# Initialisation of the sum-of-squares buffer for the first RMS norm, whose columns are filled by the Scalar and Vector engines

A Trainium2 kernel in raw Bass, reviewed for correctness before it was run.

## The reference

~~~python
import math
import jax, jax.numpy as jnp
from jax import lax
import numpy as np
D_MODEL = 1024
BATCH = 1
SEQ = 256
DEPTH = 1
DEC_BATCH = 8
DEC_SEQ = 1
PAST_LEN = 2048
PAGE_SIZE = 128
D_MIX = D_MODEL
CONV_CH = D_MIX // 2
CONV_WIDTH = 31
GDN_HEADS = 4
GDN_DK = 128
GDN_DV = 128
GDN_QK = GDN_HEADS * GDN_DK
GDN_V = GDN_HEADS * GDN_DV
QKV_CH = 2 * GDN_QK + GDN_V
SHORT_CONV = 4
GDN_CHUNK = 64
N_MEM = 256
X_HEADS = 4
X_HEAD_DIM = D_MODEL // X_HEADS
N_EXPERTS = 32
TOP_K = 4
D_EXPERT = D_MODEL
SWIGLU_LIMIT = 7.0
SWIGLU_ALPHA = 1.702
NORM_EPS = 1e-6
OFF_QKV = 2 * CONV_CH
OFF_Z = OFF_QKV + QKV_CH
OFF_A = OFF_Z + GDN_V
OFF_B = OFF_A + GDN_HEADS
P_IN = OFF_B + GDN_HEADS
kernel_name = 'hymba_conformer_gdn_moe_step'
def rmsnorm(x, g):
    xf = x.astype(jnp.float32)
    y = xf * lax.rsqrt(jnp.mean(xf * xf, axis=-1, keepdims=True) + NORM_EPS)
    return (y * g.astype(jnp.float32)).astype(x.dtype)
def layernorm(x, g, b):
    xf = x.astype(jnp.float32)
    mu = jnp.mean(xf, axis=-1, keepdims=True)
    var = jnp.mean(jnp.square(xf - mu), axis=-1, keepdims=True)
    y = (xf - mu) * lax.rsqrt(var + NORM_EPS) * g.astype(jnp.float32) + b.astype(jnp.float32)
    return y.astype(x.dtype)
def l2norm(x):
    return x * lax.rsqrt(jnp.sum(x * x, axis=-1, keepdims=True) + NORM_EPS)
def causal_depthwise(xh, w):
    return lax.conv_general_dilated(xh, w[:, None, :].astype(xh.dtype), (1,), 'VALID',
                                    dimension_numbers=('NWC', 'WIO', 'NWC'),
                                    feature_group_count=xh.shape[-1])
def conformer_mixer(u_glu, hist, w_dw, b_dw, ln_g, ln_b):
    glu = u_glu[..., :CONV_CH] * jax.nn.sigmoid(u_glu[..., CONV_CH:])
    xh = jnp.concatenate([hist.astype(glu.dtype), glu], axis=1)
    c = causal_depthwise(xh, w_dw) + b_dw.astype(glu.dtype)
    c = layernorm(c, ln_g, ln_b)
    return jax.nn.silu(c), xh[:, -(CONV_WIDTH - 1):]
def gdn_inputs(u, hist, w_sc, a_log, dt_bias):
    n, t, _ = u.shape
    xh = jnp.concatenate([hist.astype(u.dtype), u[..., OFF_QKV:OFF_Z]], axis=1)
    qkv = jax.nn.silu(causal_depthwise(xh, w_sc)).astype(jnp.float32)
    q = l2norm(qkv[..., :GDN_QK].reshape(n, t, GDN_HEADS, GDN_DK)) * (GDN_DK ** -0.5)
    k = l2norm(qkv[..., GDN_QK:2 * GDN_QK].reshape(n, t, GDN_HEADS, GDN_DK))
    v = qkv[..., 2 * GDN_QK:].reshape(n, t, GDN_HEADS, GDN_DV)
    a = u[..., OFF_A:OFF_B].astype(jnp.float32)
    b = u[..., OFF_B:P_IN].astype(jnp.float32)
    g = -jnp.exp(a_log.astype(jnp.float32)) * jax.nn.softplus(a + dt_bias.astype(jnp.float32))
    beta = jax.nn.sigmoid(b)
    return q, k, v, g, beta, xh[:, -(SHORT_CONV - 1):]
def gdn_chunked(q, k, v, g, beta, s0):
    n, t, h, _ = q.shape
    dv = v.shape[-1]
    nc = t // GDN_CHUNK
    def chunks(a):
        a = a.reshape((n, nc, GDN_CHUNK, h) + a.shape[3:])
        return jnp.moveaxis(jnp.moveaxis(a, 1, 0), 3, 2)
    qc, kc, vc = chunks(q), chunks(k), chunks(v)
    gc = jnp.cumsum(chunks(g), axis=-1)
    bc = chunks(beta)
    causal = jnp.tril(jnp.ones((GDN_CHUNK, GDN_CHUNK), dtype=bool))
    strict = jnp.tril(jnp.ones((GDN_CHUNK, GDN_CHUNK), dtype=bool), k=-1)
    diff = gc[..., :, None] - gc[..., None, :]
    decay = jnp.where(causal, jnp.exp(jnp.where(causal, diff, 0.0)), 0.0)
    k_beta = kc * bc[..., None]
    v_beta = vc * bc[..., None]
    lower = jnp.where(strict, jnp.einsum('...ik,...jk->...ij', k_beta, kc) * decay, 0.0)
    eye = jnp.eye(GDN_CHUNK, dtype=jnp.float32)
    t_inv = lax.linalg.triangular_solve(eye + lower, jnp.broadcast_to(eye, lower.shape),
                                        left_side=True, lower=True, unit_diagonal=True)
    u = t_inv @ v_beta
    w = t_inv @ (k_beta * jnp.exp(gc)[..., None])
    intra = jnp.where(causal, jnp.einsum('...ik,...jk->...ij', qc, kc) * decay, 0.0)
    def step(s, inp):
        q_c, k_c, u_c, w_c, g_c, a_c = inp
        v_new = u_c - w_c @ s
        o = (q_c * jnp.exp(g_c)[..., None]) @ s + a_c @ v_new
        g_last = g_c[..., -1:]
        s = s * jnp.exp(g_last)[..., None] + jnp.einsum(
            'nhck,nhcv->nhkv', k_c * jnp.exp(g_last - g_c)[..., None], v_new)
        return s, o
    s_fin, o = lax.scan(step, s0, (qc, kc, u, w, gc, intra))
    o = jnp.moveaxis(jnp.moveaxis(o, 2, 3), 0, 1).reshape(n, t, h, dv)
    return o, s_fin
def gdn_recurrent(q, k, v, g, beta, s0):
    def step(s, inp):
        q_t, k_t, v_t, g_t, b_t = inp
        s = s * jnp.exp(g_t)[..., None, None]
        v_t = (v_t - jnp.einsum('nhkv,nhk->nhv', s, k_t)) * b_t[..., None]
        s = s + jnp.einsum('nhk,nhv->nhkv', k_t, v_t)
        return s, jnp.einsum('nhkv,nhk->nhv', s, q_t)
    xs = tuple(jnp.moveaxis(a, 1, 0) for a in (q, k, v, g, beta))
    s_fin, o = lax.scan(step, s0, xs)
    return jnp.moveaxis(o, 0, 1), s_fin
def memory_kv(mem, g_mem, w_mk, w_mv):
    n = mem.shape[0]
    m = rmsnorm(mem, g_mem)
    mk = (m @ w_mk).reshape(n, N_MEM, X_HEADS, X_HEAD_DIM)
    mv = (m @ w_mv).reshape(n, N_MEM, X_HEADS, X_HEAD_DIM)
    return mk, mv
def cross_attn(h, mem_k, mem_v, w_q, w_o):
    n, t, _ = h.shape
    q = (h @ w_q).reshape(n, t, X_HEADS, X_HEAD_DIM)
    s = jnp.einsum('bthd,bmhd->bhtm', q, mem_k.astype(q.dtype)).astype(jnp.float32) * (X_HEAD_DIM ** -0.5)
    p = jax.nn.softmax(s, axis=-1).astype(h.dtype)
    o = jnp.einsum('bhtm,bmhd->bthd', p, mem_v.astype(h.dtype)).reshape(n, t, X_HEADS * X_HEAD_DIM)
    return (o @ w_o).astype(h.dtype)
def moe(h, w_r, b_r, w_gu, b_gu, w_dn, b_dn):
    n, t, d = h.shape
    ht = h.reshape(n * t, d)
    logits = (ht @ w_r + b_r).astype(jnp.float32)
    top_val, top_idx = lax.top_k(logits, TOP_K)
    gate = jax.nn.softmax(top_val, axis=-1)
    dense_gate = jnp.einsum('mk,mke->me', gate, jax.nn.one_hot(top_idx, N_EXPERTS, dtype=jnp.float32))
    out = jnp.zeros((n * t, d), jnp.float32)
    for e in range(N_EXPERTS):
        gu = ht @ w_gu[e] + b_gu[e]
        x_glu = jnp.minimum(gu[:, :D_EXPERT], SWIGLU_LIMIT)
        x_lin = jnp.clip(gu[:, D_EXPERT:], -SWIGLU_LIMIT, SWIGLU_LIMIT)
        act = x_glu * jax.nn.sigmoid(SWIGLU_ALPHA * x_glu) * (x_lin + 1.0)
        out = out + dense_gate[:, e:e + 1] * (act @ w_dn[e] + b_dn[e]).astype(jnp.float32)
    return out.reshape(n, t, d).astype(h.dtype)
def decoder_layer(x, mem_k, mem_v, conv_hist, sc_hist, s0, p, chunked):
    n, t, _ = x.shape
    h = rmsnorm(x, p['g_mix'])
    u = h @ p['w_in']
    conv_out, conv_new = conformer_mixer(u[..., :OFF_QKV] + p['b_glu'], conv_hist,
                                         p['w_dw'], p['b_dw'], p['ln_g'], p['ln_b'])
    q, k, v, g, beta, sc_new = gdn_inputs(u, sc_hist, p['w_sc'], p['a_log'], p['dt_bias'])
    if chunked:
        o, s_new = gdn_chunked(q, k, v, g, beta, s0)
    else:
        o, s_new = gdn_recurrent(q, k, v, g, beta, s0)
    z = u[..., OFF_Z:OFF_A].reshape(n, t, GDN_HEADS, GDN_DV).astype(jnp.float32)
    o = rmsnorm(o, p['g_onorm']) * jax.nn.silu(z)
    mixed = jnp.concatenate([conv_out, o.reshape(n, t, GDN_V).astype(x.dtype)], axis=-1) @ p['w_out']
    x = x + mixed
    x = x + cross_attn(rmsnorm(x, p['g_xattn']), mem_k, mem_v, p['w_xq'], p['w_xo'])
    x = x + moe(rmsnorm(x, p['g_moe']), p['w_router'], p['b_router'], p['w_gu'], p['b_gu'],
                p['w_dn'], p['b_dn'])
    return x, conv_new, sc_new, s_new
def setup_inputs(seed: int = 0) -> dict:
    key = jax.random.key(seed)
    ks = iter(jax.random.split(key, 48))
    def nrm(shape, scale):
        return scale * jax.random.normal(next(ks), shape, jnp.float32)
    def gain(shape):
        return 1.0 + nrm(shape, 0.02)
    a_log = jnp.log(jax.random.uniform(next(ks), (DEPTH, GDN_HEADS), jnp.float32, 1.0, 16.0))
    dt = jnp.exp(jax.random.uniform(next(ks), (DEPTH, GDN_HEADS), jnp.float32,
                                    math.log(1e-3), math.log(1e-1)))
    dt_bias = dt + jnp.log(-jnp.expm1(-dt))
    return {
        'x_prompt': nrm((BATCH, SEQ, D_MODEL), 1.0),
        'mem_prompt': nrm((BATCH, N_MEM, D_MODEL), 1.0),
        'x_sample': nrm((DEC_BATCH, DEC_SEQ, D_MODEL), 1.0),
        'state_conformer_conv': nrm((DEPTH, DEC_BATCH, CONV_WIDTH - 1, CONV_CH), 0.5),
        'state_gdn_conv': nrm((DEPTH, DEC_BATCH, SHORT_CONV - 1, QKV_CH), 1.0),
        'state_gdn': nrm((DEPTH, DEC_BATCH, GDN_HEADS, GDN_DK, GDN_DV), 0.2),
        'cache_mem_k': nrm((DEPTH, DEC_BATCH, N_MEM, X_HEADS, X_HEAD_DIM), 1.0),
        'cache_mem_v': nrm((DEPTH, DEC_BATCH, N_MEM, X_HEADS, X_HEAD_DIM), 1.0),
        'w_in': nrm((DEPTH, D_MODEL, P_IN), D_MODEL ** -0.5),
        'b_glu': nrm((DEPTH, 2 * CONV_CH), 0.02),
        'w_dw': nrm((DEPTH, CONV_WIDTH, CONV_CH), CONV_WIDTH ** -0.5),
        'b_dw': nrm((DEPTH, CONV_CH), 0.02),
        'ln_g': gain((DEPTH, CONV_CH)),
        'ln_b': nrm((DEPTH, CONV_CH), 0.02),
        'w_sc': nrm((DEPTH, SHORT_CONV, QKV_CH), SHORT_CONV ** -0.5),
        'a_log': a_log,
        'dt_bias': dt_bias,
        'g_onorm': gain((DEPTH, GDN_DV)),
        'w_out': nrm((DEPTH, D_MIX, D_MODEL), D_MIX ** -0.5),
        'g_mix': gain((DEPTH, D_MODEL)),
        'g_xattn': gain((DEPTH, D_MODEL)),
        'g_mem': gain((DEPTH, D_MODEL)),
        'w_xq': nrm((DEPTH, D_MODEL, D_MODEL), D_MODEL ** -0.5),
        'w_mk': nrm((DEPTH, D_MODEL, D_MODEL), D_MODEL ** -0.5),
        'w_mv': nrm((DEPTH, D_MODEL, D_MODEL), D_MODEL ** -0.5),
        'w_xo': nrm((DEPTH, D_MODEL, D_MODEL), D_MODEL ** -0.5),
        'g_moe': gain((DEPTH, D_MODEL)),
        'w_router': nrm((DEPTH, D_MODEL, N_EXPERTS), D_MODEL ** -0.5),
        'b_router': nrm((DEPTH, N_EXPERTS), 0.01),
        'w_gu': nrm((DEPTH, N_EXPERTS, D_MODEL, 2 * D_EXPERT), D_MODEL ** -0.5),
        'b_gu': nrm((DEPTH, N_EXPERTS, 2 * D_EXPERT), 0.01),
        'w_dn': nrm((DEPTH, N_EXPERTS, D_EXPERT, D_MODEL), D_EXPERT ** -0.5),
        'b_dn': nrm((DEPTH, N_EXPERTS, D_MODEL), 0.01),
        'g_final': gain((D_MODEL,)),
    }
def reference(x_prompt, mem_prompt, x_sample, state_conformer_conv, state_gdn_conv, state_gdn,
              cache_mem_k, cache_mem_v, w_in, b_glu, w_dw, b_dw, ln_g, ln_b, w_sc, a_log, dt_bias,
              g_onorm, w_out, g_mix, g_xattn, g_mem, w_xq, w_mk, w_mv, w_xo, g_moe, w_router,
              b_router, w_gu, b_gu, w_dn, b_dn, g_final):
    yp, ys = x_prompt, x_sample
    nb = x_prompt.shape[0]
    pc, pg, ps, pk, pv, sc, sg, ss = [], [], [], [], [], [], [], []
    for l in range(DEPTH):
        p = {'w_in': w_in[l], 'b_glu': b_glu[l], 'w_dw': w_dw[l], 'b_dw': b_dw[l],
             'ln_g': ln_g[l], 'ln_b': ln_b[l], 'w_sc': w_sc[l], 'a_log': a_log[l],
             'dt_bias': dt_bias[l], 'g_onorm': g_onorm[l], 'w_out': w_out[l], 'g_mix': g_mix[l],
             'g_xattn': g_xattn[l], 'w_xq': w_xq[l], 'w_xo': w_xo[l], 'g_moe': g_moe[l],
             'w_router': w_router[l], 'b_router': b_router[l], 'w_gu': w_gu[l], 'b_gu': b_gu[l],
             'w_dn': w_dn[l], 'b_dn': b_dn[l]}
        mk, mv = memory_kv(mem_prompt, g_mem[l], w_mk[l], w_mv[l])
        yp, c_new, g_new, s_new = decoder_layer(
            yp, mk, mv,
            jnp.zeros((nb, CONV_WIDTH - 1, CONV_CH), yp.dtype),
            jnp.zeros((nb, SHORT_CONV - 1, QKV_CH), yp.dtype),
            jnp.zeros((nb, GDN_HEADS, GDN_DK, GDN_DV), jnp.float32),
            p, True)
        pc.append(c_new)
        pg.append(g_new)
        ps.append(s_new.astype(x_prompt.dtype))
        pk.append(mk)
        pv.append(mv)
        ys, c2, g2, s2 = decoder_layer(
            ys, cache_mem_k[l], cache_mem_v[l], state_conformer_conv[l], state_gdn_conv[l],
            state_gdn[l].astype(jnp.float32), p, False)
        sc.append(c2.astype(state_conformer_conv.dtype))
        sg.append(g2.astype(state_gdn_conv.dtype))
        ss.append(s2.astype(state_gdn.dtype))
    y_prompt = rmsnorm(yp, g_final)
    y_sample = rmsnorm(ys, g_final)
    return (y_prompt, y_sample, jnp.stack(pc), jnp.stack(pg), jnp.stack(ps), jnp.stack(pk),
            jnp.stack(pv), jnp.stack(sc), jnp.stack(sg), jnp.stack(ss))
_drawn_inputs = setup_inputs
def setup_inputs(seed=0):
    import zlib
    import numpy as np
    out = dict(_drawn_inputs(seed))
    spreads = {}
    factors = {'g_xattn': 7.455, 'g_mem': 2.748, 'b_gu': 8.0, 'b_dn': 8.0, 'g_final': 2.782}
    for name, (base, spread) in spreads.items():
        noise = np.random.default_rng([zlib.crc32(name.encode()), seed]).standard_normal(out[name].shape)
        drawn = base * np.exp(spread * noise) if base else spread * noise
        out[name] = __import__('jax').numpy.asarray(drawn.astype(out[name].dtype))
    for name, factor in factors.items():
        out[name] = (out[name] * factor).astype(out[name].dtype)
    return out
~~~

## The kernel before

This version failed with a data race:

~~~text
RaceCondition: Single-core race (core 0)
WRITE(small) without proper synchronization with prior op WRITE(small) which is DVE instruction #4, but this WRITE is only synchronized with DVE instructions through #0.
Prior Instruction I-3402 : DVE Memset out=[dt.float32@small_set+444:[[512, 128], [1, 3]]] mode=Const constant=1065353216  update:S[dve_step]++1
Current Instruction I-2906 : ACT Activation wait:S[x0_in]>=16 out=[dt.float32@region_m_set+3072:[[8192, 128], [1, 1024]], dt.float32@small_set+444:[[512, 128], [1, 1]]] in=[dt.float32@region_m_set:[[8192, 128], [1, 1024]], 0, 1, 0] func=ActivationFunctionType.Square  update:S[x_ss]++1
~~~

Parts that the change does not touch are left out, as marked.

~~~python
import math
from contextlib import ExitStack
import concourse.bass as bass
from concourse import mybir
ALU = mybir.AluOpType
ACT = mybir.ActivationFunctionType
AX = mybir.AxisListType
F32 = mybir.dt.float32
I32 = mybir.dt.int32
U32 = mybir.dt.uint32
P = 128
def pre_moe_jobs(levels, sample_groups):
    jobs = [("param", 0)] + [("xn_t", c) for c in range(8)] + [("x_t", c) for c in range(8)]
    jobs += [("param", 1), ("qkv", 0), ("short_hist",), ("ab",), ("qkv", 1), ("ab_t",)]
    jobs += [("qkv", f) for f in range(2, 4)] + [("conv_hist", j) for j in range(2)]
    jobs += [("qkv", f) for f in range(4, 12)]
    jobs += [("z", 0), ("decay_small",)]
    jobs += [("decay_row", 0), ("decay_row", 1), ("beta_row", 0), ("beta_row", 1)]
    jobs += [("l2", f) for f in (4, 5, 6, 7, 0, 1, 2, 3)] + [("z", 1), ("kk", 0), ("kk", 1)]
    jobs += [("inv_t", 0, 0), ("inv_t", 0, 1)]
    fill = [[("z", 2)], [("v_tok", 0), ("v_tok", 1)], [("z", 3)], [("k_tok", 0), ("k_tok", 1), ("qk", 0), ("qk", 1)]]
    fill += [[(n, i)] for i in range(4) for n in ("glu_b", "glu_a")]
# ... lines 23 to 51 left out
def bass_hymba_step(nc, a, outs):
# ... lines 53 to 56 left out
    TP = x_prompt.shape[1]
    TS = x_sample.shape[0]
    T = TP + TS
    D = x_prompt.shape[2]
    KT = D // P
    NT = TP // P
    H = st_gdn.shape[2]
    BH = TS * H
    E = w_gu.shape[1]
    TAPS = w_dw.shape[1]
    HC = TAPS - 1
    SC = w_sc.shape[1]
    HS = SC - 1
    QF = w_sc.shape[2] // P
    CF = w_dw.shape[2] // P
    NMEM = mem_prompt.shape[1]
    XH = cache_k.shape[3]
    XD = cache_k.shape[4]
    LEVELS = 7
    SLOTS = 64
    EPS = 1e-6
    SCATTER_BANKS = (7, 6, 0, 1)
    ADD_ORDER = [4 * (n % 2) + n // 2 for n in range(8)]
    GROUP = 4
    NG = BH // GROUP
    ROWS = [(0, 0, P), (1, P, P), (2, TP, TS)]
    with ExitStack() as ctx:
        def sb(name, shape, dt=F32):
            t = ctx.enter_context(nc.sbuf_tensor(name, shape, dt))
            return t[tuple(slice(None) for _ in shape)]
        sems = {}
        def sem(name):
            if name not in sems:
                sems[name] = ctx.enter_context(nc.semaphore(name))
            return sems[name]
        bank = [ctx.enter_context(nc.psum_tensor(f"bank{i}", [P, 512], F32)) for i in range(8)]
        JOB = {key: n for n, key in enumerate(pre_moe_jobs(LEVELS, NG))}
        N_PRE = len(JOB)
        TAIL = {("y_t", i): b for i, b in enumerate((2, 3, 4, 5, 7, 6))}
# ... lines 96 to 179 left out
        NKV = len(kv)
# ... lines 181 to 215 left out
        q_scratch = nc.dram_tensor("q_scratch", (TS, D), F32, kind="Internal").ap()
        PR = {}
# ... lines 218 to 222 left out
        PAR_ROWS = at
        DW_ROWS = TAPS * CF
# ... lines 225 to 250 left out
        smx = small[:, 440:444]
        x_ss = small[:, 444:447]
        x_rs = small[:, 448:451]
        m_ss = small[:, 452:454]
# ... lines 255 to 262 left out
        GROUPS = [("qkv", w_in, 1024), ("qkv", w_in, 1536), ("qkv", w_in, 2048), ("z", w_in, 2560),
# ... lines 264 to 266 left out
        LAST = [("qkv", 3), ("qkv", 7), ("qkv", 11), ("z", 3), ("glu_b", 3), ("glu_a", 3), ("mk", 1), ("mk", 3),
# ... lines 268 to 272 left out
        PIECES = 6
        NSLOT = 8
        UNROLL = 4
# ... lines 276 to 941 left out
        def _(act):
# ... lines 943 to 980 left out
            act.wait_ge(sem("x0_in"), 16)
            act.activation(xn_tok[:, 0, :], x_tok[:, 0, :], ACT.Square, accum_out=x_ss[:, 0:1]).then_inc(
                sem("x_ss"), 1)
            act.wait_ge(sem("const"), 1)
            act.wait_ge(sem("x_ss"), 3)
            link(act.activation(x_rs, x_ss, ACT.Ln, bias=eps_t[:, 0:1], scale=1.0 / D))
            act.activation(x_rs, x_rs, ACT.Exp, scale=-0.5).then_inc(sem("x_rs"), 1)
            act.wait_ge(sem("x_rs"), 1)
# ... lines 989 to 1048 left out
            z_copy(1)
            def glu_gate(i):
                wait_filled(act, "glu_b", i)
                if i >= 2:
                    wait_drained(act, "glu_a", i - 2)
                drained(act.activation(sig[:, i % 2, :], ps(("glu_b", i))[:, 0:T], ACT.Sigmoid,
                                       bias=pcol("b_glu", CF + i)), ("glu_b", i))
            order = sorted(JOB, key=JOB.get)
            for key in order[JOB[("inv_t", 0, 0)]:JOB[("w_neg",)]]:
                if key[0] == "inv_x":
                    lv, c = key[1:]
                    wait_filled(act, *key)
                    drained(act.copy(inv_x[c].rearrange("p h n -> p (h n)"), ps(key)[:, :]), key)
                elif key[0] == "glu_b":
                    glu_gate(key[1])
                elif key[0] == "z":
                    z_copy(key[1])
            for i in range(H):
                wait_drained(act, "z", i)
            wait_filled(act, "w_neg")
            drained(act.mul(w_neg.rearrange("p h n -> p (h n)"), ps(("w_neg",))[:, :], -1.0), ("w_neg",))
            for c in range(NT):
                wait_filled(act, "v_new", c)
                drained(act.copy(v_new[c].rearrange("p h n -> p (h n)"), ps(("v_new", c))[:, :]), ("v_new", c))
            for j in range(3):
                wait_filled(act, "tail_g", j)
                drained(act.copy(tail_g_rows[j], ps(("tail_g", j))[0:HS + TS, :]), ("tail_g", j))
            wait_filled(act, "tail_c")
            drained(act.copy(tail_rows[0:HC + TS, :], ps(("tail_c",))[0:HC + TS, :]), ("tail_c",))
            ln_exp_table()
            wait_filled(act, "s_decay")
            act.activation(s_eg, ps(("s_decay",))[:, 0:BH], ACT.Exp)
            drained(act.copy(s_beta, ps(("s_decay",))[:, BH:2 * BH]), ("s_decay",))
            for c in range(8):
                wait_filled(act, "mem_t", c)
                drained(act.mul(memT[:, c, :], ps(("mem_t", c))[:, 0:NMEM], pcol("mem", c)), ("mem_t", c))
            act.wait_ge(sem("mem_in"), 16)
            for t in range(2):
                link(act.activation(mkT[:, 4 * t:4 * t + 4, :].rearrange("p c n -> p (c n)"), mem_tok[:, t, :],
                                    ACT.Square, accum_out=m_ss[:, t:t + 1]))
            link(act.activation(m_rs, m_ss, ACT.Ln, bias=eps_t[:, 0:1], scale=1.0 / D))
            link(act.activation(m_rs, m_rs, ACT.Exp, scale=-0.5))
            for j in range(4):
                hf, t = divmod(j, 2)
                wait_filled(act, "mk", j)
                drained(act.mul(mk_tok[:, t, hf * 512:(hf + 1) * 512], ps(("mk", j))[:, :], m_rs[:, t:t + 1]),
                        ("mk", j))
            wait_drained(act, "s_read")
            for h in range(H):
                wait_drained(act, "o_t", 1)
                act.activation(mix[:, h, :], mix[:, H + h, :], ACT.Square).then_inc(sem("o_sq"), 1)
            for h in range(H):
                wait_filled(act, "o_norm", h)
                drained(act.activation(mix[:, h, :], ps(("o_norm", h))[:, 0:T], ACT.Ln, bias=eps_t[:, 0:1],
                                       scale=1.0 / P), ("o_norm", h))
            for h in range(H):
                wait_drained(act, "o_norm", h)
            act.activation(mix[:, 0:H, :], mix[:, 0:H, :], ACT.Exp, scale=-0.5).then_inc(sem("o_inv_root"), 1)
            def mv_copy(j):
                hf, t = divmod(j, 2)
                wait_filled(act, "mv", j)
                drained(act.mul(mv_tok[:, t, hf * 512:(hf + 1) * 512], ps(("mv", j))[:, :], m_rs[:, t:t + 1]),
                        ("mv", j))
            mv_copy(0)
            mv_copy(1)
            for j in range(4):
                wait_filled(act, "mk_t", j)
                drained(act.copy(mkT[:, 2 * j:2 * j + 2, :].rearrange("p a b -> p (a b)"), ps(("mk_t", j))[:, :]),
                        ("mk_t", j))
            wait_drained(act, "ln_mean")
            act.activation(glu[:, :, 0:T], conv, ACT.Square).then_inc(sem("ln_sq"), 1)
            mv_copy(2)
            act.wait_ge(sem("o_scaled"), 1)
            inv_root(("ln_var",), T, 1.0 / (CF * P))
            act.activation(zg, zg, ACT.Silu).then_inc(sem("z_silu"), 1)
            act.wait_ge(sem("ln_scaled"), 1)
            for f in range(CF):
                act.activation(mix[:, f, :], conv[:, f, :], ACT.Silu, scale=pcol("ln_g", f),
                               bias=pcol("ln_b", f)).then_inc(sem("mix_conv"), 1)
            ln_exp_table()
            mv_copy(3)
            for d in range(8):
                gain_and_square("w_out", d, "xattn", x2_sq, "h_xattn", "x2_sq")
            token_roots(("x_norm",), P, x2_rs, "x2_rs", eps_t[:, 3:4])
            wait_filled(act, "q_s")
            for h in range(XH):
                ins = act.mul(q_s[:, h * XD:(h + 1) * XD], ps(("q_s",))[32 * h:32 * h + TS, 0:XD],
                              x2_rs[32 * h:32 * h + TS, 2:3])
            drained(ins, ("q_s",))
            for d in range(8):
                wait_filled(act, "xq", d)
                drained(act.copy(qT[:, d, :], ps(("xq", d))[:, 0:T]), ("xq", d))
            act.wait_ge(sem("s_neg_max"), 1)
            act.wait_ge(sem("q_scratch"), 16)
            act.activation(s_pr, ps(("s_score_t",))[0:BH, 0:NMEM], ACT.Exp, bias=smx[0:BH, 0:1],
                           accum_out=smx[0:BH, 1:2]).then_inc(sem("s_exp"), 1)
            for t in range(2):
                for hp in range(2):
                    act.wait_ge(sem("neg_max"), 2 * t + hp + 1)
                    for u in range(2):
                        h = 2 * hp + u
                        ins = act.activation(probs[:, t, h, :], ps(("score", t, hp))[:, u * NMEM:(u + 1) * NMEM],
                                             ACT.Exp, scale=x2_rs[:, t:t + 1], bias=nmx[:, 4 * t + h:4 * t + h + 1],
                                             accum_out=ssum[:, 4 * t + h:4 * t + h + 1])
                    drained(ins, ("score", t, hp))
            for t in range(2):
                for hp in range(2):
                    wait_filled(act, "prob_t", t, hp)
                    drained(act.copy(pT[:, 2 * hp:2 * hp + 2, :, t * P:(t + 1) * P],
                                     ps(("prob_t", t, hp))[:, :].rearrange("p (h u t) -> p h u t", h=2, u=2)),
                            ("prob_t", t, hp))
            wait_filled(act, "s_attn", 0)
            drained(act.copy(s_attn_rows, ps(("s_attn", 0))[:, :]), ("s_attn", 0))
            for d in range(8):
                gain_and_square("xo", d, "moe", x3_sq, "h_moe", "x3_sq")
            wait_filled(act, "logits")
            drained(act.copy(folded, ps(("logits",))[:, 0:T]), ("logits",))
            wait_filled(act, "moe_norm")
            link(act.activation(x3_rs[:, 0:2], ps(("moe_norm",))[:, 0:4:2], ACT.Ln, bias=eps_t[:, 0:1], scale=1.0 / D))
            link(act.activation(x3_rs[0:TS, 2:3], ps(("moe_norm",))[0:TS, 4:5], ACT.Ln, bias=eps_t[0:TS, 0:1],
                                scale=1.0 / D))
            act.activation(x3_rs[:, 0:2], x3_rs[:, 0:2], ACT.Exp, scale=-0.5)
            drained(act.activation(x3_rs[0:TS, 2:3], x3_rs[0:TS, 2:3], ACT.Exp, scale=-0.5), ("moe_norm",))
            wait_drained(act, "moe_norm")
            for i in range(6):
                t, hf = divmod(i, 2)
                m = ROWS[t][2]
                wait_filled(act, "h_tok", i)
                drained(act.mul(h_tok[0:m, t, hf * 512:(hf + 1) * 512].rearrange("p (s v q) -> p s v q", s=2, v=2),
                                ps(("h_tok", i))[0:m, :].rearrange("p (s q v) -> p s v q", s=2, v=2),
                                x3_rs[0:m, t:t + 1]), ("h_tok", i))
                if i == 3:
                    act.wait_ge(sem("top8"), 1)
                    for t2 in range(3):
                        act.activation(gate[:, t2, :], lg[:, t2, 0:E], ACT.Exp, bias=neg_top[:, t2:t2 + 1]).then_inc(
                            sem("gate_exp"), 1)
            act.wait_ge(sem("routed"), 2)
            n_items = act.value_load(n_items_i[0:1, 0:1], min_val=E, max_val=5 * E)
            def scatter_matrix(i):
                act.wait_ge(sem("scat_t"), i + 1)
                act.copy(scat, bank[6][:, 0:T]).then_inc(sem("scat_sb"), 1)
            def gathered_rows(i):
                act.wait_ge(sem("gathered"), i + 1)
                act.copy(hg_rows, bank[2][:, :]).then_inc(sem("hg_rows_ready"), 1)
            def gathered_columns(i):
                act.wait_ge(sem("hg_t"), i + 1)
                act.copy(hg.rearrange("p c m -> p (c m)"), bank[3][:, :]).then_inc(sem("hg_ready"), 1)
            act.preload_act_table(ACT.Sigmoid)
            gathered_rows(0)
            gathered_columns(0)
            with act.Fori(0, n_items) as i:
                scatter_matrix(i)
                act.wait_ge(sem("glu_clipped"), i + 1)
                act.activation(sg, xg, ACT.Sigmoid, scale=1.702).then_inc(sem("sigmoid"), 1)
                gathered_rows(i + 1)
                act.wait_ge(sem("act_turned"), i + 1)
                act.copy(act_t.rearrange("p c m -> p (c m)"), bank[4][:, :]).then_inc(sem("act_t_ready"), 1)
                gathered_columns(i + 1)
                act.wait_ge(sem("piece_used"), PIECES * i + PIECES)
                act.copy(y_rows, bank[5][:, :]).then_inc(sem("y_ready"), 1)
            scatter_matrix(n_items)
            ln_exp_table()
            def final_root(t):
                m = ROWS[t][2]
                act.wait_ge(sem("f_sum"), t + 1)
                link(act.activation(f_rs[0:m, t:t + 1], f_sum[0:m, t:t + 1], ACT.Ln, bias=eps_t[0:m, 0:1],
                                    scale=1.0 / D))
                act.activation(f_rs[0:m, t:t + 1], f_rs[0:m, t:t + 1], ACT.Exp, scale=-0.5).then_inc(sem("f_rs"), 1)
            def final_squares(t, hf):
                m = ROWS[t][2]
                i = 2 * t + hf
                wait_filled(act, "y_t", i)
                act.activation(hT[0:m, 0:2, :].rearrange("p a b -> p (a b)")[:, 0:512], ps(("y_t", i))[0:m, :],
                               ACT.Square, accum_out=f_ss[0:m, i:i + 1]).then_inc(sem("f_ss"), 1)
            final_squares(0, 0)
            final_squares(0, 1)
            final_squares(1, 0)
            final_root(0)
            final_squares(1, 1)
            final_squares(2, 0)
            final_root(1)
            final_squares(2, 1)
            final_root(2)
        @block.vector
        def _(dve):
            chain = [0]
            def link(ins):
                chain[0] += 1
                ins.then_inc(sem("dve_step"), 1)
                dve.wait_ge(sem("dve_step"), chain[0])
            def add_squares(sq, k, s):
                dve.wait_ge(sem(f"{s}_sq"), k + 1)
                ins = dve.tensor_tensor(sq[:, 0:T], sq[:, 0:T], sq[:, k * T:(k + 1) * T], ALU.add)
                if k < KT - 1:
                    link(ins)
                else:
                    ins.then_inc(sem(f"{s}_sum"), 1)
            dve.memset(u_raw[:, :, 0:HS], 0.0)
            dve.memset(glu[:, :, 0:HC], 0.0)
            dve.memset(ab, 0.0)
            link(dve.memset(x_ss, 1.0))
            dve.wait_ge(sem("xs_in"), 16)
            dve.tensor_tensor_reduce(xn_tok[0:TS, 2, :], x_tok[0:TS, 2, :], x_tok[0:TS, 2, :], 1.0, 0.0, ALU.mult,
                                     ALU.add, x_ss[0:TS, 2:3]).then_inc(sem("x_ss"), 1)
            dve.wait_ge(sem("x1_in"), 16)
            dve.tensor_tensor_reduce(xn_tok[:, 1, :], x_tok[:, 1, :], x_tok[:, 1, :], 1.0, 0.0, ALU.mult, ALU.add,
                                     x_ss[:, 1:2]).then_inc(sem("x_ss"), 1)
            dve.wait_ge(sem("x_rs"), 1)
            dve.tensor_scalar(xn_tok[:, 0, :], x_tok[:, 0, :], x_rs[:, 0:1], None, ALU.mult).then_inc(sem("xn0"), 1)
            dve.tensor_scalar(xn_tok[0:TS, 2, :], x_tok[0:TS, 2, :], x_rs[0:TS, 2:3], None, ALU.mult).then_inc(
                sem("xn2"), 1)
            def param(i):
                n = PAR_ROWS if i == 0 else DW_ROWS
                wait_filled(dve, "param", i)
                drained(dve.tensor_copy(par[:, i, 0:n], ps(("param", i))[:, 0:n]), ("param", i))
            param(0)
            wait_drained(dve, "param", 0)
            for c in range(0, 8, 2):
                wait_filled(dve, "xn_t", c)
                drained(dve.tensor_scalar(hT[:, c, :], ps(("xn_t", c))[:, 0:T], pcol("mix", c), None, ALU.mult),
                        ("xn_t", c))
            for c in range(0, 8, 2):
                wait_filled(dve, "x_t", c)
                drained(dve.tensor_copy(xT[:, c, :], ps(("x_t", c))[:, 0:T]), ("x_t", c))
            param(1)
            dve.tensor_reduce(fold, ident[:, :].rearrange("p (c n) -> p n c", n=E), AX.X, ALU.add).then_inc(
                sem("fold"), 1)
            wait_drained(dve, "param", 1)
            wait_filled(dve, "short_hist")
            drained(dve.tensor_copy(short_hist.rearrange("p f b j -> p (f b j)"),
                                    ps(("short_hist",))[:, 0:QF * TS * HS]), ("short_hist",))
            wait_drained(dve, "short_hist")
            def decay_inputs():
                wait_filled(dve, "ab")
                drained(dve.tensor_copy(folded, ps(("ab",))[:, 0:T]), ("ab",))
                wait_filled(dve, "ab_t")
                dve.wait_ge(sem("ab_par"), 32)
                dve.tensor_copy(ab[:, 0:2, :], ps(("ab_t",))[:, 0:16].rearrange("p (t n) -> p t n", t=2))
                drained(dve.tensor_copy(ab[0:TS, 2, :], ps(("ab_t",))[0:TS, 16:24]), ("ab_t",))
                wait_drained(dve, "ab_t")
                dve.tensor_tensor(tt_, ab[:, :, 0:4], dtb.unsqueeze(1).to_broadcast([P, 3, H]), ALU.add).then_inc(
                    sem("dt_sum"), 1)
            def conv_short(f):
                wait_drained(dve, "qkv", f)
                for j in range(SC):
                    w = pcol("w_sc", j * QF + f)
                    src = u_raw[:, f, j:j + TP]
                    if j == 0:
                        link(dve.tensor_scalar(qkv[:, f, 0:TP], src, w, None, ALU.mult))
                        link(dve.tensor_scalar(qkv[:, f, TP:T], short_hist[:, f, :, 0], w, None, ALU.mult))
                    elif j < HS:
                        link(dve.scalar_tensor_tensor(out=qkv[:, f, TP:T], in0=short_hist[:, f, :, j], scalar=w,
                                                      in1=qkv[:, f, TP:T], op0=ALU.mult, op1=ALU.add))
                    else:
                        link(dve.scalar_tensor_tensor(out=qkv[:, f, TP:T], in0=u_raw[:, f, HS + TP:HS + T], scalar=w,
                                                      in1=qkv[:, f, TP:T], op0=ALU.mult, op1=ALU.add))
                    if j:
                        ins = dve.scalar_tensor_tensor(out=qkv[:, f, 0:TP], in0=src, scalar=w, in1=qkv[:, f, 0:TP],
                                                       op0=ALU.mult, op1=ALU.add)
                        if j < SC - 1:
                            link(ins)
                        else:
                            ins.then_inc(sem("qkv_conv"), 1)
            def gates():
                dve.wait_ge(sem("softplus"), 1)
                link(dve.scalar_tensor_tensor(out=tt_, in0=tt_, scalar=0.0, in1=ta, op0=ALU.max, op1=ALU.add))
                dve.scalar_tensor_tensor(out=g_log, in0=tt_, scalar=-1.0,
                                         in1=ealog.unsqueeze(1).to_broadcast([P, 3, H]), op0=ALU.mult,
                                         op1=ALU.mult).then_inc(sem("g_log"), 1)
                dve.wait_ge(sem("g_log"), 1)
                link(dve.tensor_scalar(eb, eb, 1.0, None, ALU.add))
                link(dve.reciprocal(beta, eb))
            for f in range(QF):
                conv_short(f)
                if f == 0:
                    decay_inputs()
                if f == 2:
                    gates()
            for c in range(NT):
                dve.tensor_tensor(inv_x[c], tri[:, :].unsqueeze(1).to_broadcast([P, H, P]),
                                  g_log[:, c, :].unsqueeze(2).to_broadcast([P, H, P]), ALU.mult).then_inc(
                    sem("decay_row"), 1)
            for c in range(NT):
                dve.tensor_tensor(inv_t[c], ident[:, :].unsqueeze(1).to_broadcast([P, H, P]),
                                  beta[:, c, :].unsqueeze(2).to_broadcast([P, H, P]), ALU.mult).then_inc(
                    sem("beta_row"), 1)
            for j, v in enumerate((g_log, beta)):
                ins = dve.tensor_tensor(s_rhs[0:TS, j * BH:(j + 1) * BH].rearrange("p (b h) -> p b h", b=TS),
                                        ident[0:TS, 0:TS].unsqueeze(2).to_broadcast([TS, TS, H]),
                                        v[0:TS, 2, :].unsqueeze(1).to_broadcast([TS, TS, H]), ALU.mult)
            ins.then_inc(sem("s_rhs"), 1)
            wait_filled(dve, "decay_small")
            drained(dve.tensor_copy(gs[:, 0:16], ps(("decay_small",))[:, 0:16]), ("decay_small",))
            wait_drained(dve, "decay_small")
            dve.tensor_tensor(gs[:, 16:24], gs[:, 8:16], gs[:, 0:8], ALU.subtract).then_inc(sem("gs"), 1)
            for c in range(NT):
                wait_filled(dve, "decay_row", c)
                for h in range(H):
                    ins = dve.tensor_scalar(decay[c][:, h, :], ps(("decay_row", c))[:, h * P:(h + 1) * P],
                                            gs[:, 4 * c + h:4 * c + h + 1], 0.0, ALU.subtract, ALU.min)
                ins.then_inc(sem("decay_diff"), 1)
            dve.wait_ge(sem("ge"), 1)
            link(dve.tensor_tensor(bg.rearrange("p (c h) -> p c h", c=2), beta[:, 0:2, :],
                                   ge[:, 0:8].rearrange("p (c h) -> p c h", c=2), ALU.mult))
            for c in range(NT):
                wait_drained(dve, "decay_row", c)
                link(dve.tensor_tensor(decay[c], decay[c], tri[:, :].unsqueeze(1).to_broadcast([P, H, P]), ALU.mult))
            def unit_vectors(n, fs):
                dve.wait_ge(sem("inv_len"), n)
                for f in fs:
                    dve.tensor_tensor(qkv[:, f, :], qkv[:, f, :], inv_len[:, f, :], ALU.mult).then_inc(
                        sem("unit"), 1)
            unit_vectors(1, range(H, 2 * H))
            def per_head(v, c):
                return v[:, 4 * c:4 * c + 4].unsqueeze(2).to_broadcast([P, H, P])
            def by_head(key):
                return ps(key)[:, :].rearrange("p (h n) -> p h n", h=H)
            for c in range(NT):
                wait_filled(dve, "kk", c)
                dve.scalar_tensor_tensor(out=neg_l[c].rearrange("p h n -> p (h n)"), in0=ps(("kk", c))[:, :],
                                         scalar=-1.0, in1=decay[c].rearrange("p h n -> p (h n)"), op0=ALU.mult,
                                         op1=ALU.mult).then_inc(sem(f"drained{job(('kk', c)) % 8}"), 1)
                wait_drained(dve, "kk", c)
                wait_drained(dve, "beta_row", c)
                link(dve.tensor_tensor(neg_l[c], neg_l[c], beta_row[c], ALU.mult))
                link(dve.tensor_copy(inv_u[c], ident[:, :].unsqueeze(1).to_broadcast([P, H, P])))
                dve.wait_ge(sem("masks"), 3 * LEVELS)
                dve.copy_predicated(inv_u[c], masks[:, 0, :].bitcast(U32).unsqueeze(1).to_broadcast([P, H, P]),
                                    neg_l[c]).then_inc(sem("inv_start"), 1)
            conv_steps = [(f, j) for pair in ((0, 1), (2, 3)) for j in range(TAPS + 4) for f in pair]
            conv_mark = [chain[0]] * CF
            def conv_some(n):
                for f, j in conv_steps[:n]:
                    dve.wait_ge(sem("dve_step"), conv_mark[f])
                    src = glu[:, f, j:j + TP]
                    sample = conv[:, f, TP:T]
                    if j == 0:
                        wait_drained(dve, "glu_a", f)
                        ins = dve.tensor_scalar(conv[:, f, 0:TP], src, dw(0, f), pcol("b_dw", f), ALU.mult, ALU.add)
                    elif j < TAPS:
                        ins = dve.scalar_tensor_tensor(out=conv[:, f, 0:TP], in0=src, scalar=dw(j, f),
                                                       in1=conv[:, f, 0:TP], op0=ALU.mult, op1=ALU.add)
                    elif j == TAPS:
                        wait_drained(dve, "conv_hist", f // 2)
                        w = par[:, 1, 0:DW_ROWS].rearrange("p (j f) -> p f j", f=CF)[:, f, 0:HC]
                        ins = dve.tensor_tensor(conv_hist[:, f], conv_hist[:, f],
                                                w.unsqueeze(1).to_broadcast([P, TS, HC]), ALU.mult)
                    elif j == TAPS + 1:
                        ins = dve.tensor_reduce(sample, conv_hist[:, f], AX.X, ALU.add)
                    elif j == TAPS + 2:
                        ins = dve.scalar_tensor_tensor(out=sample, in0=glu[:, f, HC + TP:HC + T], scalar=dw(HC, f),
                                                       in1=sample, op0=ALU.mult, op1=ALU.add)
                    else:
                        dve.tensor_scalar(sample, sample, pcol("b_dw", f), None, ALU.add).then_inc(
                            sem("conv_done"), 1)
                        continue
                    chain[0] += 1
                    ins.then_inc(sem("dve_step"), 1)
                    conv_mark[f] = chain[0]
                del conv_steps[:n]
            order = sorted(JOB, key=JOB.get)
            for key in order[JOB[("inv_t", 0, 0)]:JOB[("w_neg",)]]:
                if key[0] == "inv_t" and key[1] >= 4 or key[0] == "inv_d" and key[1] >= 5:
                    conv_some(4)
                if key == ("inv_x", 1, 0):
                    unit_vectors(2, range(H))
                    dve.wait_ge(sem("unit"), 2 * H)
                elif key == ("inv_x", 2, 0):
                    dve.tensor_tensor(s_kq.rearrange("p (b h) -> p h b", b=TS), qkv[:, 0:H, TP:T],
                                      qkv[:, H:2 * H, TP:T], ALU.mult).then_inc(sem("s_kq"), 1)
                    dve.tensor_tensor(q_g[1], q_g[1], qkv[:, 0:H, P:2 * P], ALU.mult).then_inc(sem("q_g"), 1)
                elif key[0] == "v_tok":
                    c = key[1]
                    wait_filled(dve, *key)
                    drained(dve.tensor_tensor(v_beta[c], by_head(key),
                                              beta[:, c, :].unsqueeze(2).to_broadcast([P, H, P]), ALU.mult), key)
                elif key[0] == "k_tok":
                    c = key[1]
                    wait_filled(dve, *key)
                    dve.tensor_tensor(k_bg[c], by_head(key), per_head(bg, c), ALU.mult)
                    drained(dve.tensor_tensor(k_dec[c], by_head(key), per_head(ge[:, 16:24], c), ALU.mult), key)
                elif key[0] == "qk":
                    wait_filled(dve, *key)
                    drained(dve.tensor_tensor(intra[key[1]], by_head(key), decay[key[1]], ALU.mult), key)
                elif key[0] == "inv_t":
                    lv, c = key[1:]
                    wait_filled(dve, *key)
                    drained(dve.tensor_copy(inv_t[c].rearrange("p h n -> p (h n)"), ps(key)[:, :]), key)
                elif key[0] == "inv_d":
                    lv, c = key[1:]
                    wait_filled(dve, *key)
                    drained(dve.copy_predicated(inv_u[c], masks[:, lv, :].bitcast(U32).unsqueeze(1).to_broadcast(
                        [P, H, P]), by_head(key)), key)
                elif key[0] == "glu_a":
                    i = key[1]
                    wait_filled(dve, *key)
                    wait_drained(dve, "glu_b", i)
                    drained(dve.scalar_tensor_tensor(out=glu[:, i, HC:HC + T], in0=ps(key)[:, 0:T],
                                                     scalar=pcol("b_glu", i), in1=sig[:, i % 2, :], op0=ALU.add,
                                                     op1=ALU.mult), key)
            wait_filled(dve, "state", 0)
# ... lines 1450 to 1686 left out
_INS = ["x_prompt", "mem_prompt", "x_sample", "state_conformer_conv", "state_gdn_conv", "state_gdn", "cache_mem_k",
# ... lines 1688 to 1690 left out
_OUTS = [(1, 256, 1024), (8, 1, 1024), (1, 1, 30, 512), (1, 1, 3, 1536), (1, 1, 4, 128, 128), (1, 1, 256, 4, 256),
         (1, 1, 256, 4, 256), (1, 8, 30, 512), (1, 8, 3, 1536), (1, 8, 4, 128, 128)]
def kernel(**inputs):
# ... lines 1694 to 1699 left out
    for name in _INS:
        v = _np.ascontiguousarray(inputs[name])
        arrays[f"in_{name}"] = v
        args.append(nc.dram_tensor(f"in_{name}", v.shape, _mybir.dt.from_np(v.dtype), kind="ExternalInput").ap())
    outs = [nc.dram_tensor(f"out_{i}", s, _mybir.dt.float32, kind="ExternalOutput").ap()
# ... lines 1705 to 1709 left out
~~~

## The change

The first norm takes row sums of squares of three token tiles into the three columns of `x_ss`: ScalarE does tile 0, VectorE does tiles 1 and 2, and ScalarE turns all three into inverse roots in one Ln/Exp pair. Tile 2 has only `TS` sample rows, so the other partitions of its column need a finite filler. The change restricts the 1.0 fill to that column, so VectorE no longer writes a column that ScalarE fills independently and neither engine has to wait for the other.

~~~diff
--- before.py
+++ after.py
@@ -1245,9 +1245,9 @@
                     ins.then_inc(sem(f"{s}_sum"), 1)
             dve.memset(u_raw[:, :, 0:HS], 0.0)
             dve.memset(glu[:, :, 0:HC], 0.0)
             dve.memset(ab, 0.0)
-            link(dve.memset(x_ss, 1.0))
+            link(dve.memset(x_ss[:, 2:3], 1.0))
             dve.wait_ge(sem("xs_in"), 16)
             dve.tensor_tensor_reduce(xn_tok[0:TS, 2, :], x_tok[0:TS, 2, :], x_tok[0:TS, 2, :], 1.0, 0.0, ALU.mult,
                                      ALU.add, x_ss[0:TS, 2:3]).then_inc(sem("x_ss"), 1)
             dve.wait_ge(sem("x1_in"), 16)
~~~

## The check

The check is the build for the chip, then a run in the instruction-level simulator with its race detector on. The run must end, and the outputs must be finite and agree with the reference within bounds. The ways it can end:

A. it passes
B. a data race: two accesses to the same memory (SBUF, PSUM or DRAM) that nothing orders, a PSUM bank conflict among them
C. a semaphore race: a wait that different increments can meet, or an increment or clear that is not ordered with a wait and can change what the wait sees
D. deadlock or hang: instructions wait on each other for ever, whether the build finds the cycle, the simulator stops, or the run times out
E. NaN or inf turns up in an output or on the way
F. wrong values: finite, but they differ from the reference by more than the check allows
G. a read of memory that was never written or still holds another tile's data, or an access out of bounds
H. the build refuses the kernel: no space, an operand or instruction that the hardware rules do not allow, or a check of the builder such as low-precision accumulation
I. the chip stops the program with an error

## The review, before the run

**The reported race.** The old memset covered `small+444..446` on all partitions. ACT's `accum_out=x_ss[:, 0:1]` writes element 444 after waiting only on `x0_in`. The new memset covers element 446 alone. ACT's early write (444) and DVE's fill (446) are now disjoint, so this pair is closed without a wait. The tool message gives element-exact patterns (`[1, 3]` against `[1, 1]`), so adjacent columns should not be merged.

**Each column of `x_ss`.**
- Column 0 is written on all 128 partitions by ACT's Square and by nothing else shown. The message lists the accumulator output only under `out`, so losing the old 1.0 costs nothing; a sum that added to memory would have been wrong by 1.0 before.
- Column 1 is written on all 128 partitions by the second `tensor_tensor_reduce`, with start value 0.0. It needs no fill.
- Column 2 is set to 1.0 on 128 partitions, then `x_ss[0:TS, 2:3]` is overwritten. `link` increments `dve_step` and waits for `chain[0]` = 1 between them, so this same-engine write-after-write is ordered. The number of links is unchanged, so later `chain` and `conv_mark` values do not move.

**The reader.** `act.activation(x_rs, x_ss, ACT.Ln, ...)` reads 128 x 3 values after `act.wait_ge(sem("x_ss"), 3)`. The shown increments are one from ACT's Square and two from DVE's reductions, exactly three, so no subset can meet the wait. The memset reaches ACT transitively: memset, `dve_step` wait, reduction, `x_ss` increment. Every element read has been written. Filler rows give Ln(1/1024 + eps), finite, and Exp gives about 32.

**Semaphore `x_ss`.** Two engines increment it, but the only visible wait is for the full total, so the order of arrival does not matter. The ACT self-dependency on column 0 is covered by the same wait.

**Scratch in `xn_tok`.** The squares land in tiles 0, 1 and 2 before the normalised rows do. DVE rewrites tiles 0 and 2 after `dve.wait_ge(sem("x_rs"), 1)`. ACT posts that only after `x_ss` >= 3, so all three squaring passes are complete. The rewrite of tile 1 is in omitted lines; ACT has already passed the same wait, so it is ordered if done there.

**`x_rs`.** The Ln goes through `link`, then the in-place Exp increments `x_rs`. ACT itself waits on `x_rs`. DVE reads it after its own wait.

**Inputs.** DVE waits for `xs_in` and `x1_in`, ACT for `x0_in`, each at 16. This matches one DMA each, although the issue code is not shown.

**Deadlock.** No wait was added. DVE needs only its memset and two loads before supplying its two increments; ACT needs its load and `const`. There is no cycle.

**Neighbours in `small`.** `smx` ends at 444, `x_ss` uses 444..446 and `x_rs` starts at 448. No overlap appears in the shown definitions.

**Build.** `x_ss[:, 2:3]` is a `[128, 1]` fp32 slice, the form already used for the reduction outputs. No dtype, quadrant or space question is new.

**Numerics.** The valid sums are the same, and filler rows of tile 2 are not used in the shown row-limited multiply `x_tok[0:TS, 2, :]`.

**Least trusted place.** The earlier stop came at one of the first ACT instructions, so that run says nothing about the rest of this long hand-synchronised kernel. Reuse of the region holding `x_tok` and `xn_tok`, and the omitted DMA and PE blocks, cannot be closed from the shown lines. A second unordered access there is the main residual risk. The visible later waits, such as `drained`/`wait_filled` pairs and in-place `link` chains, are consistent.

Chances: A 80%, B 9%, C 2%, D 2%, E 1%, F 4%, G 1%, H 1%, I 0%.

Forecast: A.

## The result

The version failed with a data race.

~~~text
RaceCondition: Single-core race (core 0)
WRITE(hT) without proper synchronization with prior op WRITE(hT) which is Activation instruction #426, but this WRITE is only synchronized with Activation instructions through #425.
Prior Instruction I-3374 : ACT Activation wait:S[filled2]>=27 out=[dt.float32@hT_set:[[2112, 128], [1, 512]], dt.float32@small_set+464:[[512, 128], [1, 1]]] in=[dt.float32@bank2_set:[[512, 128], [1, 512]], 0, 1, 0] func=ActivationFunctionType.Square  update:S[f_ss]++1
Current Instruction I-3376 : ACT Activation wait:S[filled3]>=27 out=[dt.float32@hT_set:[[2112, 128], [1, 512]], dt.float32@small_set+465:[[512, 128], [1, 1]]] in=[dt.float32@bank3_set:[[512, 128], [1, 512]], 0, 1, 0] func=ActivationFunctionType.Square  update:S[f_ss]++1
~~~

## The repair

A later version passed the same check. Against the failing version:

~~~diff
--- before.py
+++ after.py
@@ -1212,19 +1212,23 @@
                 m = ROWS[t][2]
                 act.wait_ge(sem("f_sum"), t + 1)
                 link(act.activation(f_rs[0:m, t:t + 1], f_sum[0:m, t:t + 1], ACT.Ln, bias=eps_t[0:m, 0:1],
                                     scale=1.0 / D))
                 act.activation(f_rs[0:m, t:t + 1], f_rs[0:m, t:t + 1], ACT.Exp, scale=-0.5).then_inc(sem("f_rs"), 1)
             def final_squares(t, hf):
                 m = ROWS[t][2]
                 i = 2 * t + hf
                 wait_filled(act, "y_t", i)
-                act.activation(hT[0:m, 0:2, :].rearrange("p a b -> p (a b)")[:, 0:512], ps(("y_t", i))[0:m, :],
+                if i < 4:
+                    squared = hT.rearrange("p a b -> p (a b)")[0:m, i * 512:(i + 1) * 512]
+                else:
+                    squared = (rn, sig)[i - 4].rearrange("p a b -> p (a b)")[0:m, 0:512]
+                act.activation(squared, ps(("y_t", i))[0:m, :],
                                ACT.Square, accum_out=f_ss[0:m, i:i + 1]).then_inc(sem("f_ss"), 1)
             final_squares(0, 0)
             final_squares(0, 1)
             final_squares(1, 0)
             final_root(0)
             final_squares(1, 1)
             final_squares(2, 0)
             final_root(1)
             final_squares(2, 1)
~~~

## Why

**Fault.** All six final squares dump their unwanted elementwise result in one place. `final_squares` writes `hT[0:m, 0:2, :].rearrange("p a b -> p (a b)")[:, 0:512]` whatever `t` and `hf` are, so every call covers elements 0 to 511 of `hT`. The PSUM bank, the wait on it and the accumulator column depend on `i = 2 * t + hf`, and the row count `m` depends on `t`; the destination columns depend on neither.

**Which two calls.** `TAIL` maps `y_t` 0 to bank 2 and `y_t` 1 to bank 3. The prior instruction reads `bank2_set` and accumulates into `small_set+464`. The current one reads `bank3_set` and accumulates into the next word, `+465`. These are `final_squares(0, 0)` and `final_squares(0, 1)`, which stand next to each other. Both have `m` = 128 and the same output, `hT_set:[[2112, 128], [1, 512]]`.

**Why nothing orders them.** The second call waits only through `wait_filled(act, "y_t", i)`, printed as `wait:S[filled3]>=27`. That wait tells ACT that bank 3 is full, not that ACT's own previous write has landed. The first call posts `f_ss`, but ACT waits on no `f_ss` before the second call. The tool therefore finds the write ordered through Activation #425, one short of #426. For two overlapping compute writes on ScalarE, as here, or on VectorE, standing on the same engine does not count as order for this checker; the kernel acknowledges that elsewhere with `link`, which on the Vector engine posts `dve_step` and waits for it.

**Relation to the change.** The change touches only the memset of `x_ss`. `final_squares` is the same text in both versions. The earlier run stopped at the `x_ss` pair; with the fill narrowed to column 2 that report is gone, and the run reached the end of the ACT block, where it met this older fault.

**Repair.** The cure is the choice of `squared`.
- For `i < 4` the output is `hT` flattened, columns `i * 512` to `(i + 1) * 512`. The message gives 2112 elements per partition of `hT`, and 4 x 512 = 2048 fits.
- Only 64 elements remain, so the two calls with `t` = 2 (`i` = 4 and 5, `TS` = 8 rows) go to `rn` and `sig`, one each.

The four squares in `hT` no longer share a byte and the other two go to `rn` and `sig`, whose definitions are left out above, so the reported conflict is gone with no added wait. This cures it rather than silencing the check. Every line in this diff belongs to the repair. The later version passed, so the wider use of `hT` and the new use of `rn` and `sig` met no unordered neighbour, and no output depended on the squares in the old location.

**Not settled.** The run names one pair only. `final_squares(0, 1)` and `final_squares(1, 0)` have the same form with no ACT wait on `f_ss` between them, as do `(1, 1)` and `(2, 0)`; whether they would have been reported next is not run. The pairs separated by `final_root` have its `f_sum` wait and its `link` between them; the DVE lines and ACT's definition of `link` are left out above, so these pairs are not judged here. Keeping one scratch area and making ACT wait on its own completion between calls would be the other natural repair, not run.

## On a chip

Harm on a chip is unlikely and is not shown. The PSUM page of the Trainium skill calls the ScalarE queue strict FIFO, the colliding writes are scratch whose placement no output needed (the repaired version moves five of the six and passes), and the sums go to separate `f_ss` columns. No skill page measures two overlapping ScalarE writes with no wait between them, so this rests on the code and the passing run.

## The review in hindsight

The analysis of `x_ss` holds: the old report did not come back. The step that failed is the closing sentence, "The visible later waits, such as `drained`/`wait_filled` pairs and in-place `link` chains, are consistent." It did not list the SBUF destination of each call, which the wait on a filled PSUM bank does not protect here.

The review placed the residual risk in "the omitted DMA and PE blocks" and in the region of `x_tok` and `xn_tok`, but the fault stood in the printed ACT block. It gave B 9%, and the race it had in mind was a different one.

Reading `final_squares` with `i` = 0 and then 1 would have shown it. The destination slice contains no `i`, the calls `final_squares(0, 0)` and `final_squares(0, 1)` are adjacent, and the only wait between them is on `filled3`. The earlier message offered the yardstick: it counts a write as ordered only through a given instruction of an engine. The same block's `link(act.activation(mkT[:, 4 * t:4 * t + 4, :]...` for the memory squares uses a separate slice per trip and a link as well; `final_squares` has neither.

## What to carry to other kernels

A fix for the first reported race says nothing about code that lies after the point where that run stopped; here the next report came from unchanged lines near the end of the same engine's block. For every helper called repeatedly on one engine, write down its full output for two successive calls, throwaway results included, and look for a wait on that engine's own completion. A wait on the input being ready does not by itself order two writes to a shared scratch area; it does so if the producer of that input had itself waited for the first write. Giving each call its own scratch area, where dead space exists, removes this conflict between calls; the earlier and later users of that space must still be checked.
